# A change to a kernel

A Trainium2 kernel in Tile for eight cores. Each change is traced through the code before it is run; then its result is given, and at the end why.

## The inputs

From the reference program:

~~~python
D_MODEL = 1024
BATCH = 1
SEQ = 256
DEPTH = 1
N_HEADS = 8
HEAD_DIM = 64
ATTN_WIDTH = N_HEADS * HEAD_DIM
CONV_WIDTH = D_MODEL // 2
CONV_KERNEL = 31
MOBA_BLOCK = 256
MOBA_TOPK = 3
Q_CHUNK = 64
D_FF = 4 * D_MODEL
EPS = 1e-6
IN_COLS = 3 * ATTN_WIDTH + 2 * CONV_WIDTH + 2 * D_MODEL
kernel_name = "hybrid_moba_conformer_conv_block"
_drawn_inputs = setup_float32
def setup_float32(seed: int = 0) -> dict:
    key = jax.random.key(0)
    ks = jax.random.split(key, 20)
    n = jax.random.normal
    f = jnp.float32
    return {
        "x": n(ks[0], (BATCH, SEQ, D_MODEL), f),
        "g_mix": 1.0 + 0.02 * n(ks[1], (DEPTH, D_MODEL), f),
        "w_in": n(ks[2], (DEPTH, D_MODEL, IN_COLS), f) * D_MODEL ** -0.5,
        "b_glu": 0.02 * n(ks[3], (DEPTH, 2 * CONV_WIDTH), f),
        "w_dw": n(ks[4], (DEPTH, CONV_KERNEL, CONV_WIDTH), f) * CONV_KERNEL ** -0.5,
        "b_dw": 0.02 * n(ks[5], (DEPTH, CONV_WIDTH), f),
        "ln_g": 1.0 + 0.02 * n(ks[6], (DEPTH, CONV_WIDTH), f),
        "ln_b": 0.02 * n(ks[7], (DEPTH, CONV_WIDTH), f),
        "w_conv_pw": n(ks[8], (DEPTH, CONV_WIDTH, D_MODEL), f) * CONV_WIDTH ** -0.5,
        "b_conv_pw": 0.02 * n(ks[9], (DEPTH, D_MODEL), f),
        "w_attn_up": n(ks[10], (DEPTH, ATTN_WIDTH, D_MODEL), f) * ATTN_WIDTH ** -0.5,
        "w_out": n(ks[11], (DEPTH, D_MODEL, D_MODEL), f) * D_MODEL ** -0.5,
        "g_ffn": 1.0 + 0.02 * n(ks[12], (DEPTH, D_MODEL), f),
        "w_ff1": n(ks[13], (DEPTH, D_MODEL, D_FF), f) * D_MODEL ** -0.5,
        "w_ff2": n(ks[14], (DEPTH, D_FF, D_MODEL), f) * D_FF ** -0.5,
        "g_final": 1.0 + 0.02 * n(ks[15], (D_MODEL,), f),
    }
def setup_float32(seed=0):
    import zlib
    import numpy as np
    out = dict(_drawn_inputs(seed))
    spreads = {}
    factors = {'g_mix': 6.01,
     'b_glu': 8.0,
     'b_dw': 12.966,
     'ln_g': 26.14,
     'ln_b': 26.5,
     'b_conv_pw': 18.977,
     'g_ffn': 8.832,
     'g_final': 8.102}
    for name, (base, spread) in spreads.items():
        noise = np.random.default_rng([zlib.crc32(name.encode()), seed]).standard_normal(out[name].shape)
        drawn = base * np.exp(spread * noise) if base else spread * noise
        out[name] = __import__('jax').numpy.asarray(drawn.astype(out[name].dtype))
    for name, factor in factors.items():
        out[name] = (out[name] * factor).astype(out[name].dtype)
    return out
def setup_inputs():
    return {k: jnp.asarray(v).astype(jnp.bfloat16) for k, v in setup_float32(0).items()}
~~~

## The kernel

This version passes the check below.

~~~python
import concourse.bass as bass
from concourse import mybir
ALL = ("core_a", "core_b", "hbm")
A = mybir.AluOpType
F = mybir.ActivationFunctionType
E = mybir.EngineType
BF = mybir.dt.bfloat16
F32 = mybir.dt.float32
I32 = mybir.dt.int32
X = mybir.AxisListType.X
EPS = 1e-6
def input_shard_spec():
    return {
        "w_dw": (None, None, ALL),
        "b_dw": (None, ALL),
        "w_conv_pw": (None, None, ALL),
        "b_conv_pw": (None, ALL),
        "w_attn_up": (None, None, ALL),
        "w_out": (None, None, ALL),
        "g_ffn": (None, ALL),
        "w_ff1": (None, None, ALL),
        "w_ff2": (None, ALL, None),
    }
def kernel(tc, ins, outs):
    nc = tc.nc
    out = outs[0]
    v, s, g, pe, sp = nc.vector, nc.scalar, nc.gpsimd, nc.tensor, nc.sync
    G = [list(range(8))]
    with tc.sbuf_pool(name="sb", bufs=1) as P, tc.psum_pool(name="ps", bufs=7) as PP, tc.psum_pool(name="pw", bufs=1) as PW:
        def T(shape, dt=BF, name=None):
            return P.tile(shape, dt, name=name)
        def ps(shape, dt=F32):
            return PP.tile(shape, dt, name="bank", tag="bank")
        H = range(2)
        zmsg = [T([128, 38], I32, name=f"zmsg{t}") for t in H]
        zall = [T([128, 8, 38], I32, name=f"zall{t}") for t in H]
        omsg = [T([64, 128], name=f"omsg{t}") for t in H]
        oall = [T([128, 4, 128], name=f"oall{t}") for t in H]
        mmsg = [T([128, 128], name=f"mmsg{t}") for t in H]
        mall = [T([128, 8, 128], name=f"mall{t}") for t in H]
        xmsg = [T([128, 128], name=f"xmsg{t}") for t in H]
        xall = [T([128, 8, 128], name=f"xall{t}") for t in H]
        rmsg = T([128, 2, 128], name="rmsg")
        rall = T([128, 2, 128], name="rall")
        smsg = T([128, 2], I32, name="smsg")
        sall = T([128, 8, 2], I32, name="sall")
        part = [[T([128, 512], name=f"part{t}{n}") for n in H] for t in H]
        yall = [[T([128, 512], name=f"yall{t}{n}") for n in H] for t in H]
        fmsg = [T([64, 256], name=f"fmsg{t}") for t in H]
        fall = [T([64, 8, 256], name=f"fall{t}") for t in H]
        shared = zall + oall + mall + xall + [rall, sall] + yall[0] + yall[1] + fall
        x_sb = T([128, 2, 1024], name="x_sb")
        xin = ins["x"][0].rearrange("(t p) f -> p t f", p=128)
        w_in = ins["w_in"][0]
        wag = T([128, 8, 2, 64], name="wag")
        wqk = T([128, 8, 2, 64], name="wqk")
        wv = T([128, 8, 64], name="wv")
        wga = T([128, 8, 128], name="wga")
        wgc = T([128, 8, 128], name="wgc")
        prow = T([32, 128], name="prow")
        prow2 = T([32, 128], name="prow2")
        gmix = T([128, 8], name="gmix")
        gB = T([128, 512], name="gB")
        brow = T([128, 832], name="brow")
        wup = T([128, 4, 128], name="wup")
        wcv = T([128, 4, 128], name="wcv")
        wo = T([128, 8, 128], name="wo")
        xmy = T([128, 2, 128], name="xmy")
        w1 = T([128, 8, 512], name="w1")
        w2 = T([128, 4, 1024], name="w2")
        gfin = T([64, 256], name="gfin")
        warm_ps = PW.tile([128, 128], F32, name="warm")
        ones = T([128, 128], name="ones")
        ident = T([128, 128], name="ident")
        mask = T([128, 128], name="mask")
        def warm(n):
            for _ in range(n):
                pe.matmul(warm_ps[:], lhsT=ones[:], rhs=ones[:], start=True, stop=True)
        with tc.manual_schedule(engines={E.PE, E.Activation, E.DVE, E.Pool, E.SP}), \
                tc.collective(replica_groups=G, shared_outs=[a[:] for a in shared], sems=16) as cc:
            sm = list(cc.sems)
            wdw = ins["w_dw"][0]
            v.memset(prow[:], 0.0)
            s.dma_start(out=x_sb[:, 0], in_=xin[:, 0])
            s.dma_start(out=x_sb[:, 1], in_=xin[:, 1])
            pid = sp.partition_id()
            def cols(dst, c0, n):
                return sp.dma_start(out=dst, in_=w_in[:, bass.ds(pid * n + c0, n)].rearrange("(p j) d -> p j d", j=8))
            v.memset(ident[:], 0.0)
            v.memset(ones[:], 1.0)
            v.memset(brow[:], 0.0)
            v.memset(prow2[:], 0.0)
            g.affine_select(out=ident[:], in_=ident[:], compare_op=A.not_equal, fill=1.0, base=0, pattern=[[-1, 128]], channel_multiplier=1)
            cols(wag[:, :, 0], 1536, 64)
            cols(wag[:, :, 1], 2048, 64)
            g.dma_start(out=prow[0:15, :], in_=wdw[0:30, :].rearrange("(j two) c -> j (two c)", two=2))
            g.dma_start(out=prow[15:16, 0:64], in_=wdw[30:31, :])
            g.dma_start(out=prow2[0:1, :], in_=ins["g_ffn"][0:1, :])
            cols(wqk[:, :, 0], 0, 64)
            cols(wqk[:, :, 1], 512, 64)
            bgl = ins["b_glu"].rearrange("o (s n) -> o s n", s=2)
            sp.dma_start(out=brow[0:1, 704:832].rearrange("o (s d) -> o s d", s=2), in_=bgl[:, :, bass.ds(pid * 64, 64)])
            cols(wv[:], 1024, 64)
            sp.dma_start(out=brow[0:1, 0:64], in_=ins["b_dw"][0:1, :])
            cols(wga[:], 2560, 128)
            sp.dma_start(out=brow[0:1, 64:192], in_=ins["b_conv_pw"][0:1, :])
            sp.dma_start(out=brow[0:1, 192:704], in_=ins["ln_b"][0:1, :])
            sp.dma_start(out=wup[:], in_=ins["w_attn_up"][0].rearrange("(p c) n -> p c n", c=4))
            sp.dma_start(out=wcv[:], in_=ins["w_conv_pw"][0].rearrange("(p c) n -> p c n", c=4))
            sp.dma_start(out=gB[:], in_=ins["ln_g"][0].unsqueeze(0).to_broadcast([128, 512]))
            w1v = ins["w_ff1"][0].rearrange("(p j) n -> p j n", j=8)
            w2v = ins["w_ff2"][0].rearrange("(m p) n -> p m n", p=128)
            def after(load, ins):
                tc.add_manual_dep(load.ins, ins.ins.name, mybir.DependencyInfo(mybir.DependencyClass.Sync, mybir.DependencyReason.DATA))
            def ld(ins, dst, src):
                after(sp.dma_start(out=dst, in_=src), ins)
            def ld_wgc(ins):
                after(cols(wgc[:], 3584, 128), ins)
            def ld_w1(ins, *ii):
                for i in ii:
                    after(sp.dma_start(out=w1[:, 2 * i:2 * i + 2], in_=w1v[:, 2 * i:2 * i + 2]), ins)
            def ld_w2(ins, *ii):
                for i in ii:
                    after(sp.dma_start(out=w2[:, i], in_=w2v[:, i]), ins)
            def ld_gfin(ins):
                after(sp.dma_start(out=gfin[:], in_=ins_gf), ins)
            ins_gf = ins["g_final"].rearrange("(q f) -> q f", q=4).unsqueeze(0).to_broadcast([16, 4, 256])
            warm(34)
            zz = T([128, 288], name="zz")
            nhalf = T([128, 1], F32, name="nhalf")
            tiny = T([1, 1], F32, name="tiny")
            v.memset(nhalf[:], -0.5)
            v.memset(mask[:], 0.0)
            g.affine_select(out=mask[:], in_=mask[:], compare_op=A.is_ge, fill=-1e30, base=0, pattern=[[-1, 128]], channel_multiplier=1)
            s.activation(tiny[:], nhalf[0:1, :], F.Tanh)
            s.dma_start(out=gmix[:], in_=ins["g_mix"][0].rearrange("(p j) -> p j", j=8))
            v.memset(zz[:], 0.0)
            ident2 = T([128, 128], name="ident2")
            i2 = T([128, 64], name="i2")
            half = T([128, 128], name="half")
            v.memset(half[:], 0.5)
            epst = T([64, 1], F32, name="epst")
            v.memset(epst[:], EPS)
            v.tensor_scalar(ident2[:], ident[:], 2.0, None, op0=A.mult)
            v.tensor_copy(i2[0:64], ident[0:64, 0:64])
            v.tensor_copy(i2[64:128], ident[64:128, 64:128])
            B = T([128, 16], F32, name="B")
            b4 = T([64, 16], F32, name="b4")
            selq = T([128, 4, 64], name="selq")
            rsel = T([128, 2, 64], name="rsel")
            bsum = T([64, 64], F32, name="bsum")
            rpad = T([128, 2, 384], name="rpad")
            v.memset(selq[:], 0.0)
            v.tensor_reduce(B[:], ident[:].rearrange("k (r p) -> k p r", r=8), axis=X, op=A.add)
            for q in range(4):
                v.tensor_copy(selq[:, q].rearrange("k (p q) -> k q p", q=4)[:, q], B[:])
            def sel_consts():
                v.memset(rpad[:], 0.0)
                for h in H:
                    v.tensor_copy(rsel[:, h].rearrange("k (p q) -> k q p", q=4), ident[:].rearrange("k (q h p) -> k h q p", q=4, h=2)[:, h])
                v.tensor_reduce(b4[:], ident[0:64, 0:64].rearrange("k (p q) -> k p q", q=4), axis=X, op=A.add)
                v.tensor_copy(bsum[:].rearrange("k (p q) -> k p q", q=4), b4[:].unsqueeze(2).to_broadcast([64, 16, 4]))
            xT = T([128, 8, 256], name="xT")
            junk = T([128, 512], name="junk")
            junk2 = T([128, 512], F32, name="junk2")
            ms = T([128, 2, 2], F32, name="ms")
            mse = T([128, 2], F32, name="mse")
            r = T([128, 2], F32, name="r")
            dr = T([128, 2, 128], name="dr")
            gmixf = T([128, 8], F32, name="gmixf")
            hcol = T([128, 32], F32, name="hcol")
            wd = T([128, 16, 64], name="wd")
            def sq(t):
                s.activation(junk[:], x_sb[:, t, 0:512], F.Square, scale=1.0 / 32, accum_out=ms[:, t, 0:1])
                v.tensor_tensor_reduce(out=junk2[:], in0=x_sb[:, t, 512:1024], in1=x_sb[:, t, 512:1024], scale=1.0 / 1024, scalar=0.0, op0=A.mult, op1=A.add, accum_out=ms[:, t, 1:2])
            def rstd(t):
                v.tensor_scalar(mse[:, t:t + 1], ms[:, t, 0:1], ms[:, t, 1:2], EPS, op0=A.add, op1=A.add)
                g.tensor_tensor(r[:, t:t + 1], mse[:, t:t + 1], nhalf[:, 0:1], op=A.pow)
            pb, pa, pc = [None, None], [None, None], [None, None]
            def xt_mm(t):
                pc[t], pb[t], pa[t] = ps([128, 128]), ps([128, 3, 128]), ps([128, 4, 128])
                xv = x_sb[:, t].rearrange("p (f j) -> p j f", j=8)
                pe.matmul(pc[t][:], lhsT=xv[:, 4], rhs=dr[:, t], start=True, stop=True)
                for j in range(3):
                    pe.matmul(pb[t][:, j], lhsT=xv[:, 5 + j], rhs=dr[:, t], start=True, stop=True)
                for j in range(4):
                    pe.matmul(pa[t][:, j], lhsT=xv[:, j], rhs=dr[:, t], start=True, stop=True)
            def mkdr(t):
                v.tensor_scalar(dr[:, t], ident[:], r[:, t:t + 1], None, op0=A.mult)
            def ev4(t):
                ts = slice(t * 128, t * 128 + 128)
                for j in range(1, 4 if t == 0 else 2):
                    if t == 0 and j == 2:
                        s.activation(hcol[:], pt[:], F.Copy, scale=0.5)
                    s.activation(xT[:, 4 + j, ts], pb[t][:, j - 1], F.Copy, scale=gmixf[:, 4 + j:5 + j])
                v.tensor_scalar(xT[:, 4, ts], pc[t][:], gmixf[:, 4:5], None, op0=A.mult)
            def ev7(t):
                for j in (6, 7):
                    s.activation(xT[:, j, t * 128:t * 128 + 128], pb[t][:, j - 5], F.Copy, scale=gmixf[:, j:j + 1])
            def evA(t):
                ts = slice(t * 128, t * 128 + 128)
                v.tensor_tensor(xT[:, 0:4, ts], pa[t][:], gmixf[:, 0:4].unsqueeze(2).to_broadcast([128, 4, 128]), op=A.mult)
            sq(0)
            rstd(0)
            sq(1)
            mkdr(0)
            rstd(1)
            v.tensor_copy(gmixf[:], gmix[:])
            xt_mm(0)
            pt = ps([128, 32], BF)
            pe.transpose(pt[:], prow[:], ident[0:32, 0:32])
            ev4(0)
            mkdr(1)
            evA(0)
            for h in range(4):
                hs = slice(4 * h, 4 * h + 4)
                g.tensor_tensor(wd[:, hs], i2[:].unsqueeze(1).to_broadcast([128, 4, 64]), hcol[:, hs].unsqueeze(2).to_broadcast([128, 4, 64]), op=A.mult)
            gid = g.partition_id()
            g.tensor_copy(xmy[:], x_sb[:, :, bass.ds(gid * 128, 128)])
            xt_mm(1)
            ev4(1)
            evA(1)
            KO = (4, 5, 6, 7, 0, 1, 2, 3)
            def proj(dst, w, t, swap=False, stop=True):
                for i, j in enumerate(KO):
                    xs = xT[:, j, t * 128:t * 128 + 128]
                    if swap:
                        pe.matmul(dst, lhsT=xs, rhs=w(j), start=(i == 0), stop=stop and (i == 7))
                    else:
                        pe.matmul(dst, lhsT=w(j), rhs=xs, start=(i == 0), stop=stop and (i == 7))
            thg = T([64, 256], name="thg")
            qT = T([64, 256], name="qT")
            kT = T([64, 256], name="kT")
            vv = T([128, 2, 64], name="vv")
            pags, pqks, pzs, pvs, psss, ppts, pos = ([None, None] for _ in range(7))
            def pag(t):
                pags[t] = ps([128, 128])
                proj(pags[t][:], lambda j: wag[:, j].rearrange("p a d -> p (a d)"), t, stop=False)
                pe.matmul(pags[t][:], lhsT=brow[:, 704:832], rhs=ones[:], start=False, stop=True)
            def glu_act(t):
                s.activation(thg[:, t * 128:t * 128 + 128], pags[t][64:128], F.Tanh, scale=0.5)
            def glu(t):
                ts = slice(t * 128, t * 128 + 128)
                v.scalar_tensor_tensor(zz[0:64, 30 + t * 128:158 + t * 128], thg[:, ts], 1.0, pags[t][0:64], op0=A.add, op1=A.mult)
                v.scalar_tensor_tensor(zz[64:128, 29 + t * 128:157 + t * 128], thg[:, ts], 1.0, pags[t][0:64], op0=A.add, op1=A.mult)
            def qk(t):
                pqks[t] = ps([128, 128])
                proj(pqks[t][:], lambda j: wqk[:, j].rearrange("p a d -> p (a d)"), t)
            def qev(t):
                s.activation(qT[:, t * 128:t * 128 + 128], pqks[t][0:64], F.Copy, scale=0.125)
            def kev(t):
                if t:
                    s.activation(kT[:, 128:256], pqks[t][64:128], F.Copy)
                else:
                    v.tensor_copy(kT[:, 0:128], pqks[t][64:128])
            def conv(t):
                pzs[t] = pz = ps([128, 64])
                pe.matmul(pz[:], lhsT=ones[:], rhs=brow[:, 0:64], start=True, stop=False)
                for j in range(16):
                    pe.matmul(pz[:], lhsT=zz[:, t * 128 + 2 * j:t * 128 + 2 * j + 128], rhs=wd[:, j], start=False, stop=(j == 15))
            def zout(t):
                v.tensor_copy(zmsg[t][:, 0:32].bitcast(BF), pzs[t][:])
                last = v.bn_stats(zmsg[t][:, 32:38].bitcast(F32), pzs[t][:])
                cc.remote_dma_broadcast_einops(zall[t][:], zmsg[t][:], remote_sem=sm[t], repeat="R p f -> S p R f")
                cc.wait_inc(sm[t], 16, acquire=[zall[t][:]])
                return last
            def vproj(t):
                pvs[t] = ps([128, 64])
                proj(pvs[t][:], lambda j: wv[:, j], t, swap=True)
            def vev(t):
                s.activation(vv[:, t], pvs[t][:], F.Copy)
            nmx = T([128, 2], F32, name="nmx")
            sme = T([128, 2], F32, name="sme")
            rin = T([128, 2], F32, name="rin")
            pex = [T([128, 128 + 128 * t], name=f"pex{t}") for t in H]
            pno = [T([128, 128 + 128 * t], name=f"pno{t}") for t in H]
            pT = [T([128, 128 + 128 * t], name=f"pT{t}") for t in H]
            def score(t):
                n = 128 + 128 * t
                q = qT[:, t * 128:t * 128 + 128]
                psss[t] = pss = ps([128, n])
                if t:
                    pe.matmul(pss[:, 0:128], lhsT=q, rhs=kT[:, 0:128], start=True, stop=True)
                pe.matmul(pss[:, n - 128:n], lhsT=ident[:], rhs=mask[:], start=True, stop=False)
                pe.matmul(pss[:, n - 128:n], lhsT=q, rhs=kT[:, n - 128:n], start=False, stop=True)
            def smax(t):
                v.tensor_reduce(nmx[:, t:t + 1], psss[t][:], axis=X, op=A.max, negate=True)
            def sexp(t):
                s.activation(pex[t][:], psss[t][:], F.Exp, bias=nmx[:, t:t + 1], accum_out=sme[:, t:t + 1])
            def norm(t):
                v.reciprocal(rin[:, t:t + 1], sme[:, t:t + 1])
                v.tensor_scalar(pno[t][:], pex[t][:], rin[:, t:t + 1], None, op0=A.mult)
            def ptr(t):
                ppts[t] = ppt = ps([128, 128 + 128 * t], BF)
                for i in range(1 + t):
                    pe.transpose(ppt[:, 128 * i:128 * i + 128], pno[t][:, 128 * i:128 * i + 128], ident[:])
            def ptev(t):
                s.activation(pT[t][:], ppts[t][:], F.Copy)
            def pvm(t):
                pos[t] = po = ps([64, 128])
                for i in range(1 + t):
                    pe.matmul(po[:], lhsT=vv[:, i], rhs=pT[t][:, 128 * i:128 * i + 128], start=(i == 0), stop=(i == t))
            def oout(t):
                last = s.activation(omsg[t][:], pos[t][:], F.Copy)
                cc.remote_dma_broadcast_einops(oall[t][:], omsg[t][:], remote_sem=sm[2 + t], repeat="R (p c) f -> S (R p) c f", sizes={"p": 16})
                cc.wait_inc(sm[2 + t], 16, acquire=[oall[t][:]])
                return last
            thgate = [T([128, 2, 128], name=f"thgate{t}") for t in H]
            pgs = [None, None]
            def gates(t, i):
                if i == 0:
                    pgs[t] = ps([128, 2, 128])
                w = wgc if i else wga
                proj(pgs[t][:, i], lambda j: w[:, j], t)
            def gtanh(t):
                s.activation(thgate[t][:], pgs[t][:], F.Tanh, scale=0.5)
            zst = [T([128, 8, 6], F32, name=f"zst{t}") for t in H]
            mv = [T([128, 2], F32, name=f"mv{t}") for t in H]
            ve = T([128, 2], F32, name="ve")
            lr = T([128, 2], F32, name="lr")
            dl = [T([128, 128], name=f"dl{t}") for t in H]
            zg = [T([128, 512], name=f"zg{t}") for t in H]
            th = [T([128, 4, 128], name=f"th{t}") for t in H]
            cz = [T([128, 4, 128], name=f"cz{t}") for t in H]
            def ln_a(t):
                v.tensor_copy(zst[t][:], zall[t][:, :, 32:38].bitcast(F32))
                v.bn_aggr(mv[t][:], zst[t][:].rearrange("p r s -> p (r s)"))
                v.tensor_scalar(ve[:, t:t + 1], mv[t][:, 1:2], EPS, None, op0=A.add)
            def ln_p(t):
                g.tensor_tensor(lr[:, t:t + 1], ve[:, t:t + 1], nhalf[:], op=A.pow)
            def ln_b(t):
                v.scalar_tensor_tensor(zg[t][:].rearrange("p (r c) -> p r c", r=8), zall[t][:, :, 0:32].bitcast(BF), mv[t][:, 0:1],
                                       gB[:].rearrange("p (r c) -> p r c", r=8), op0=A.subtract, op1=A.mult)
            def ln_d(t):
                v.tensor_scalar(dl[t][:], ident[:], lr[:, t:t + 1], 0.5, op0=A.mult, op1=A.mult)
            pzts = [None, None]
            def ln_c(t):
                pzts[t] = pzt = [ps([128, 2, 128]) for _ in H]
                zv = zg[t][:].rearrange("p (f c) -> p c f", c=4)
                lb = brow[:, 192:704].rearrange("o (f c) -> o c f", c=4)
                for c in range(4):
                    d = pzt[c // 2][:, c % 2]
                    pe.matmul(d, lhsT=lb[:, c], rhs=half[:], start=True, stop=False)
                    pe.matmul(d, lhsT=zv[:, c], rhs=dl[t][:], start=False, stop=True)
            def silu(t):
                for h in H:
                    s.activation(th[t][:, 2 * h:2 * h + 2], pzts[t][h][:], F.Tanh)
                    v.scalar_tensor_tensor(cz[t][:, 2 * h:2 * h + 2], th[t][:, 2 * h:2 * h + 2], 1.0, pzts[t][h][:], op0=A.add, op1=A.mult)
            m0 = [T([128, 128], F32, name=f"m0{t}") for t in H]
            m1 = [T([128, 128], F32, name=f"m1{t}") for t in H]
            def branch_a(t):
                p = ps([128, 128])
                for c in range(4):
                    pe.matmul(p[:], lhsT=wup[:, c], rhs=oall[t][:, c], start=(c == 0), stop=(c == 3))
                v.scalar_tensor_tensor(m0[t][:], thgate[t][:, 0], 1.0, p[:], op0=A.add, op1=A.mult)
            def branch_c(t):
                p = ps([128, 128])
                pe.matmul(p[:], lhsT=brow[:, 64:192], rhs=ones[:], start=True, stop=False)
                for c in range(4):
                    pe.matmul(p[:], lhsT=wcv[:, c], rhs=cz[t][:, c], start=False, stop=(c == 3))
                v.scalar_tensor_tensor(m1[t][:], thgate[t][:, 1], 1.0, p[:], op0=A.add, op1=A.mult)
            def merge(t):
                last = v.tensor_tensor(mmsg[t][:], m0[t][:], m1[t][:], op=A.add)
                cc.remote_dma_broadcast_einops(mall[t][:], mmsg[t][:], remote_sem=sm[4 + t], repeat="R (p j) f -> S (R p) j f", sizes={"p": 16})
                cc.wait_inc(sm[4 + t], 16, acquire=[mall[t][:]])
                return last
            hg = T([128, 1], F32, name="hg")
            def ghalf():
                pt2 = ps([128, 32], BF)
                pe.transpose(pt2[:], prow2[:], ident[0:32, 0:32])
                s.activation(hg[:], pt2[:, 0:1], F.Copy, scale=0.5)
            junk3 = T([128, 128], name="junk3")
            px2 = [None, None]
            xl = [None, None]
            def x2(t):
                px2[t] = p = ps([128, 128])
                pe.matmul(p[:], lhsT=xmy[:, t], rhs=ident2[:], start=True, stop=False)
                for j in range(8):
                    pe.matmul(p[:], lhsT=wo[:, j], rhs=mall[t][:, j], start=False, stop=(j == 7))
                xl[t] = v.tensor_scalar(xmsg[t][:], p[:], hg[:], None, op0=A.mult)
                cc.remote_dma_broadcast_einops(xall[t][:], xmsg[t][:], remote_sem=sm[6 + t], repeat="R (p j) f -> S (R p) j f", sizes={"p": 16})
                cc.wait_inc(sm[6 + t], 16, acquire=[xall[t][:]])
                return xl[t]
            xr = [T([128, 128], name=f"xr{t}") for t in H]
            def x2rows(t):
                s.activation(xr[t][:], px2[t][:], F.Copy, scale=0.5)
                p = ps([128, 128], BF)
                pe.transpose(p[:], xr[t][:], ident[:])
                s.activation(rmsg[:, t], p[:], F.Copy)
                s.activation(junk3[:], p[:], F.Square, accum_out=smsg[:, t:t + 1].bitcast(F32))
            def rowex():
                cc.remote_dma_broadcast_einops(sall[:], smsg[:], remote_sem=sm[8], repeat="R p f -> S p R f")
                cc.wait_inc(sm[8], 16, acquire=[sall[:]])
                cc.remote_dma_broadcast_einops(rall[:].rearrange("p t c -> p (t c)"), rmsg[:].rearrange("p t c -> p (t c)"), remote_sem=sm[9], rearrange="R (S p) c -> S (R p) c", sizes={"p": 16})
                cc.wait_inc(sm[9], 16, acquire=[rall[:]])
            rl = [T([128, 4, 128], name=f"rl{t}") for t in H]
            aT = [T([128, 4, 128], name=f"aT{t}") for t in H]
            r2e = T([128, 2], F32, name="r2e")
            r2 = T([128, 2], F32, name="r2")
            pf0 = []
            def ff1_0(j0, j1):
                if j0 == 0:
                    pf0.extend(ps([128, 128]) for _ in range(4))
                order = [(j, m) for j in range(j0, j1) for m in range(4)] if j1 < 8 else [(j, m) for m in range(4) for j in range(j0, j1)]
                for j, m in order:
                    pe.matmul(pf0[m][:], lhsT=w1[:, j, 128 * m:128 * m + 128], rhs=xall[0][:, j], start=(j == 0), stop=(j == 7))
                    if j == 7:
                        s.activation(rl[0][:, m], pf0[m][:], F.Relu)
                        v.tensor_tensor(aT[0][:, m], rl[0][:, m], rl[0][:, m], op=A.mult)
            def ff1_1():
                for h in H:
                    p = ps([128, 2, 128])
                    for m in H:
                        for j in range(8):
                            pe.matmul(p[:, m], lhsT=w1[:, j, 128 * (2 * h + m):128 * (2 * h + m) + 128], rhs=xall[1][:, j], start=(j == 0), stop=(j == 7))
                    hs = slice(2 * h, 2 * h + 2)
                    s.activation(rl[1][:, hs], p[:], F.Relu)
                    v.tensor_tensor(aT[1][:, hs], rl[1][:, hs], rl[1][:, hs], op=A.mult)
            def rstats():
                v.tensor_reduce(r2e[:], sall[:].bitcast(F32).rearrange("p r t -> p t r"), axis=X, op=A.add)
                v.tensor_scalar(r2e[:], r2e[:], 1.0 / 1024, EPS, op0=A.mult, op1=A.add)
                v.reciprocal(r2[:], r2e[:])
            pf2 = {}
            def ff2_mm(t, n, ms):
                if ms[0] == 0:
                    pf2[t, n] = [ps([128, 256]) for _ in H]
                for m in ms:
                    for h in H:
                        pe.matmul(pf2[t, n][h][:], lhsT=aT[t][:, m], rhs=w2[:, m, 512 * n + 256 * h:512 * n + 256 * h + 256], start=(m == 0), stop=(m == 3))
            def ff2(t, n):
                pp = pf2[t, n]
                s.activation(part[t][n][:, 0:256], pp[0][:], F.Copy, scale=r2[:, t:t + 1])
                v.tensor_scalar(part[t][n][:, 256:512], pp[1][:], r2[:, t:t + 1], None, op0=A.mult)
                sem = sm[10 + 2 * t + n]
                cc.remote_dma_broadcast_einops(yall[t][n][:], part[t][n][:], remote_sem=sem, rearrange="R (S p) c -> S (R p) c", sizes={"p": 16})
                cc.wait_inc(sem, 16, acquire=[yall[t][n][:]])
            fs = T([64, 2], F32, name="fs")
            fr = T([64, 2], F32, name="fr")
            fi = T([64, 2], F32, name="fi")
            pfi = [None, None]
            def resid(t):
                pfi[t] = ps([64, 256])
                for h in H:
                    pe.matmul(pfi[t][:], lhsT=rsel[:, h], rhs=rpad[:, t, 128 - 128 * h:384 - 128 * h] if h else rpad[:, t, 128:384], start=(h == 0), stop=False)
            def ysum(t, n):
                for q in H:
                    pe.matmul(pfi[t][:], lhsT=selq[:, 2 * n + q], rhs=yall[t][n][:, 256 * q:256 * q + 256], start=False, stop=(n == 1 and q == 1))
            def fsq(t):
                tt = slice(t, t + 1)
                s.activation(junk[0:64, 0:256], pfi[t][:], F.Square, scale=1.0 / 32, accum_out=fs[:, tt])
            def final(t):
                tt = slice(t, t + 1)
                pfs = ps([64, 1])
                pe.matmul(pfs[:], lhsT=bsum[:], rhs=fs[:, tt], start=True, stop=True)
                s.activation(fr[:, tt], pfs[:], F.Sqrt, bias=epst[:])
                v.reciprocal(fi[:, tt], fr[:, tt])
                v.scalar_tensor_tensor(fmsg[t][:], pfi[t][:], fi[:, tt], gfin[:], op0=A.mult, op1=A.mult)
                cc.remote_dma_broadcast_einops(fall[t][:], fmsg[t][:], remote_sem=sm[14 + t], repeat="R p f -> S p R f")
                cc.wait_inc(sm[14 + t], 16, acquire=[fall[t][:]])
            pag(0)
            glu_act(0)
            ev7(1)
            glu(0)
            qk(0)
            qev(0)
            kev(0)
            pag(1)
            glu_act(1)
            conv(0)
            z0 = zout(0)
            ld_wgc(z0)
            score(0)
            smax(0)
            sexp(0)
            vproj(0)
            vev(0)
            glu(1)
            qk(1)
            qev(1)
            kev(1)
            norm(0)
            conv(1)
            ptr(0)
            ptev(0)
            score(1)
            pvm(0)
            ln_a(0)
            ln_p(0)
            z1 = zout(1)
            ln_b(0)
            ln_d(0)
            o0 = oout(0)
            smax(1)
            ld(o0, wo[:], ins["w_out"][0].rearrange("(p j) n -> p j n", j=8))
            ld_w1(o0, 0)
            vproj(1)
            vev(1)
            gates(0, 0)
            ln_c(0)
            ln_a(1)
            ln_p(1)
            silu(0)
            sexp(1)
            norm(1)
            gates(0, 1)
            gtanh(0)
            branch_a(0)
            branch_c(0)
            e0 = merge(0)
            ptr(1)
            ptev(1)
            ln_b(1)
            ln_d(1)
            gates(1, 0)
            pvm(1)
            o1 = oout(1)
            ld_w1(o1, 1, 2)
            gates(1, 1)
            ln_c(1)
            silu(1)
            gtanh(1)
            ghalf()
            s.activation(tiny[:], epst[0:1, :], F.Sqrt)
            x0 = x2(0)
            branch_a(1)
            branch_c(1)
            e1 = merge(1)
            ld_w1(e1, 3)
            ld_w2(e1, 0)
            x2rows(0)
            ff1_0(0, 3)
            xx = x2(1)
            ld_w2(xx, 1, 2, 3)
            ld_gfin(xx)
            ff1_0(3, 6)
            ff1_0(6, 8)
            x2rows(1)
            rowex()
            sel_consts()
            ff2_mm(0, 0, [0])
            ff2_mm(0, 1, [0])
            ff1_1()
            rstats()
            g.tensor_copy(rpad[:, :, 128:256], rall[:])
            ff2_mm(0, 0, [1, 2, 3])
            ff2(0, 0)
            ff2_mm(0, 1, [1, 2, 3])
            ff2(0, 1)
            ff2_mm(1, 0, [0, 1, 2, 3])
            ff2(1, 0)
            ff2_mm(1, 1, [0, 1, 2, 3])
            ff2(1, 1)
            resid(0)
            ysum(0, 0)
            ysum(0, 1)
            fsq(0)
            resid(1)
            ysum(1, 0)
            final(0)
            ysum(1, 1)
            fsq(1)
            final(1)
            for t in H:
                eng = sp if t else s
                eng.dma_start(out=out[0, 128 * t:128 * t + 128, :].rearrange("(R p) (q f) -> p q R f", R=8, q=4), in_=fall[t][:])
~~~

## The check

Each version is built for the chip and then run in the instruction-level simulator with its race detector on. The run must end, and the outputs must be finite and agree with the reference within bounds. A version can fail by a data race, a semaphore race, a deadlock, NaN or inf, wrong values, a read of memory that it has not written, or a refusal by the build. The simulator fills memory that was never written with NaN and refuses most reads of bytes that still belong to an earlier tile. Tile gives a tile its slot at its first write; tiles of one tag take their slots in the order in which the code first writes them, while other ready work may be reordered; a deadlock over slots is found when the kernel is built.

## Change 1, to the kernel above

~~~diff
--- before.py
+++ after.py
@@ -1,5 +1,6 @@
 import concourse.bass as bass
 from concourse import mybir
+from concourse.libnrt import get_dma_mask_from_physical, logical_to_physical_core_id, PhysicalAddress
 ALL = ("core_a", "core_b", "hbm")
 A = mybir.AluOpType
 F = mybir.ActivationFunctionType
@@ -455,8 +456,6 @@
                 s.activation(fr[:, tt], pfs[:], F.Sqrt, bias=epst[:])
                 v.reciprocal(fi[:, tt], fr[:, tt])
                 v.scalar_tensor_tensor(fmsg[t][:], pfi[t][:], fi[:, tt], gfin[:], op0=A.mult, op1=A.mult)
-                cc.remote_dma_broadcast_einops(fall[t][:], fmsg[t][:], remote_sem=sm[14 + t], repeat="R p f -> S p R f")
-                cc.wait_inc(sm[14 + t], 16, acquire=[fall[t][:]])
             pag(0)
             glu_act(0)
             ev7(1)
@@ -560,6 +559,17 @@
             ysum(1, 1)
             fsq(1)
             final(1)
+            def root(c):
+                return logical_to_physical_core_id(c - c % 8)
+            def engines(c):
+                return get_dma_mask_from_physical(logical_to_physical_core_id(c), root(c))
+            for arm in tc.SwitchCoreId([E.Pool], n=128):
+                me, rank = arm.logical, arm.logical % 8
+                to = PhysicalAddress.from_phys(root(me))
+                for t in H:
+                    cc.remote_dma(fall[t][:, rank], fmsg[t][:], remote_sem=sm[14 + t], pid=to.pnc, routing_id=to.rid, dma_engine_mask=engines(me))
+                    if rank == 0:
+                        cc.wait_inc(sm[14 + t], sum(engines(me + k).bit_count() for k in range(8)), acquire=[fall[t][:]])
             for t in H:
                 eng = sp if t else s
                 eng.dma_start(out=out[0, 128 * t:128 * t + 128, :].rearrange("(R p) (q f) -> p q R f", R=8, q=4), in_=fall[t][:])
~~~

### Trace

1. Hunks in order.
 - Hunk 1 imports `get_dma_mask_from_physical`, `logical_to_physical_core_id` and `PhysicalAddress`.
 - Hunk 2 removes from `final(t)` the broadcast of `fmsg[t]` into every core's `fall[t]`, and the 16-count wait on `sm[14 + t]` that acquires `fall[t]`.
 - Hunk 3 adds `root` and `engines`, and a Pool switch of 128 arms. Each arm sends `fmsg[t]` to `fall[t][:, rank]` on the root with `sm[14 + t]`, and the arm of rank 0 alone waits.
 - Not altered: the PSUM tags, the tile sizes and the two stores to `out`.

2. Waits that leave with hunk 2. On all eight cores `cc.wait_inc(sm[14 + t], 16, acquire=[fall[t][:]])` stood between arrival of the rows and the last `dma_start`. The replacement stands under `if rank == 0`. So core 0 keeps a wait for each t, and cores 1 to 7 keep none. Whether those seven still need one depends on what lands in their `fall`, which step 6 follows.

3. Shapes. `fall[t]` is `[64, 8, 256]` bf16, so `fall[t][:, rank]` is `[64, 256]`: 64 partitions with 512 contiguous bytes each. `fmsg[t]` is `[64, 256]` bf16. Rank 0 fills bytes 0 to 511 of each partition, rank 3 fills 1536 to 2047, rank 7 fills 3584 to 4095. The eight slices are disjoint and cover the 4096 bytes, so the senders do not overwrite one another. The layout equals that of `S p R f` in the removed broadcast. It is a plain SBUF to SBUF copy with no cast and no PSUM operand, which suits a DMA.

4. Does the semaphore count agree on the root? For me = 0 the wait value is the sum of the set bits in `engines(0)` to `engines(7)`. Each sender uses `dma_engine_mask=engines(me)`, so the two sides count from the same function. If each engine in a mask posts one increment, the value is reached exactly when all eight messages have landed. The Trainium skill's page on DMA says that each participating engine's last descriptor increments the semaphore after its data, and that only the full count means that everything has landed. How `cc.remote_dma` turns a mask into increments is not printed. `sm[14]` serves t = 0 and `sm[15]` serves t = 1, so messages of the two halves cannot fill each other's count. Nothing in `sm[0]` to `sm[13]` is reused here: `sm[10 + 2 * t + n]` ends at 13.

5. Can the switch stall? Trip t = 0 on rank 0: send its own rows, then wait for seven others. Trip t = 1: send, then wait. Ranks 1 to 7 send both halves without waiting. Rank 0's late second send holds up only rank 0, and no other core needs anything from it after the `yall` exchange. Earlier Pool work, such as `g.tensor_copy(rpad[:, :, 128:256], rall[:])`, lies before the switch. On every core `fmsg[0]` is written in `final(0)` and `fmsg[1]` in `final(1)`, both before the switch in code, and the tile dependency orders the DMA read behind the DVE write. No cycle appears. The largest index used is `me + k` = 120 + 7 = 127, inside 128 arms.

6. What do cores 1 to 7 hold in `fall[t]`? Writers of `fall[t]` are now only `cc.remote_dma(fall[t][:, rank], ...)` with `to = PhysicalAddress.from_phys(root(me))`. For me = 1, `root(1)` is the physical id of 1 - 1 = 0. For me = 5 it is that of 0; for me = 7 again 0. Eight cores run, `G = [list(range(8))]`, so every destination is core 0. Core 0 receives eight slices per half; core 1 receives none, core 5 none, core 7 none. A search for any other line naming `fall` finds the declaration, `shared_outs`, the `acquire` of the `cc.wait_inc` in rank 0's arm and the store. No memset touches it.

7. What reads it there? The last loop is outside the switch: `eng.dma_start(out=out[0, 128 * t:128 * t + 128, :]..., in_=fall[t][:])`, with `s` for t = 0 and `sp` for t = 1. No test of the core encloses it. On core 1 the read covers 64 partitions of 4096 bytes that neither core 1 nor any peer has written. In the simulator such bytes are NaN, and they are copied into all 256 rows of that core's `out`. The same happens on cores 2 to 7, on every schedule.

8. Could that read be harmless? It would be if the check took only core 0's `out`. `input_shard_spec` names inputs only, and every core of the passing version wrote the whole `out`, which fits an output replicated over the cores. No printed line says which replica is compared, so this stays open. On core 0 the data is right: `acquire=[fall[t][:]]` comes after all eight messages and orders the store.

9. Is the first symptom a refused read or a NaN? `fall[t]` has its own name in a pool with bufs=1, so its bytes need not belong to an earlier tile, and the refusal for another tile's data does not apply. Unwritten bytes are filled with NaN, and a DMA copy carries them without arithmetic. What shows is NaN in the output.

10. Weighing. The routing, slices, semaphores and Pool order close on the printed lines, apart from the builder's handling of the mask and of the switch. The certain fault is that seven cores store a `fall` that nobody fills. If every core's output counts, NaN is found there on any schedule; if only the root's counts, the version would pass, with the acquire in the arm of rank 0 as the closing line. The printed requirement that outputs be finite makes NaN the forecast.

Verdict before the run: it produces NaN or inf (chance of passing: 39 in 100).

### Result

The version read memory that it had not written, or went out of bounds.

~~~text
concourse.bass_interp.WorkerFailure: Worker process crashed during simulation: 2 (exit code 1), 3 (exit code 1), 4 (exit code 1), 5 (exit code 1), 6 (exit code 1), 7 (exit code 1), 8 (exit code 1)
Worker 2 raised RuntimeError: Attempt to read data for sbuf tensor fall0_133 (id: 36) accessed memory that's uninitialized
(The other workers' errors are in this exception's `raised`, and on stderr.)
~~~

## Trying a fix

Steps 6 and 7 found this. Tensor `fall0_133` is `fall[0]`; workers 2 to 8 are likely cores 1 to 7, whose unconditional store reads a buffer that receives nothing. The same slip holds for `fall[1]`, so both stores belong in the arms of rank 0.

~~~diff
--- before.py
+++ after.py
@@ -571,5 +571,5 @@
                     if rank == 0:
                         cc.wait_inc(sm[14 + t], sum(engines(me + k).bit_count() for k in range(8)), acquire=[fall[t][:]])
-            for t in H:
-                eng = sp if t else s
-                eng.dma_start(out=out[0, 128 * t:128 * t + 128, :].rearrange("(R p) (q f) -> p q R f", R=8, q=4), in_=fall[t][:])
+                if rank == 0:
+                    for t in H:
+                        g.dma_start(out=out[0, 128 * t:128 * t + 128, :].rearrange("(R p) (q f) -> p q R f", R=8, q=4), in_=fall[t][:])
~~~

Only the core that receives all eight slices now reads `fall[0]` and `fall[1]`, and each read waits for its acquired count. Pool issues both stores after both sends, so neither send waits behind a store. The open risk is step 8: cores 1 to 7 leave `out` unwritten, which fails if every replica is compared. The engine mask's count on the root is a smaller risk. Chance of passing: 60 in 100.

The patched version passed the check.

The run confirms the cause and, in the simulator (it was not run on a chip), the two Pool stores in rank 0's arm. It cures the fault: seven cores no longer read `fall`. The check passes although those cores store nothing to `out`; whether they share it with core 0 stays open. Given up are the stores on the seven other cores and the issue of the two halves from separate queues, `s` and `sp`. No other printed line needs mending.

## Why change 1 failed

The check's rule decides: a `dma_start`'s read of SBUF bytes that were never written is refused. Before change 1 the broadcast filled `fall[t]` on all eight cores, and its wait held each store. A count announced in rank 0's arm cannot replace that, since the join pads the other arms.

On a chip (not run) seven cores would copy leftover SBUF bytes to `out`. Whether that spoils the result depends on whether the cores share `out`, which no printed line settles.

The trace in hindsight. The cause was reached in steps 6 and 7, but the predicted symptom was not. Step 9 is false: "a DMA copy carries them without arithmetic. What shows is NaN"; the simulator refuses the store's read as uninitialized. For the same reason step 7 is false in "they are copied into all 256 rows of that core's `out`", and step 10 in "NaN is found there on any schedule". Step 8 is false in "It would be if the check took only core 0's `out`", and step 10 in "if only the root's counts, the version would pass": the refused read stops seven workers whichever output is compared. Step 5 is false in "send, then wait" and "holds up only rank 0": as called here, `cc.wait_inc` holds no engine, so Pool goes on to the t = 1 send. Step 2, with "cores 1 to 7 keep none", misses that a wait after the join remains and that padding meets it. The doubt in steps 4 and 10 about masks and increments is settled for the simulator, since the patched version keeps the same sends and counts.

To carry over. When a broadcast becomes a send to one root, check every later read of the destination buffer on the other cores: unless those cores fill the buffer in another way, it must not run there, for instance by moving it under the root's test, in a switch that covers the engines issuing it. A count announced only in the root's arm does not keep the others from reading after the join.
